# A change to a kernel

A Trainium2 kernel in raw Bass. Each change is traced through the code before it is run; then its result is given, and at the end why.

## The inputs

From the reference program:

~~~python
D_MODEL = 1024
BATCH = 1
SEQ = 1024
DEPTH = 1
D_MIX = D_MODEL
GLA_WIDTH = D_MIX // 2
GLA_HEADS = 4
GLA_DV = GLA_WIDTH // GLA_HEADS
GLA_DK = GLA_DV // 2
GLA_GATE_RANK = 16
GLA_TAU = 16.0
GLA_CHUNK = 16
DIFF_WIDTH = D_MIX - GLA_WIDTH
DIFF_HEADS = 4
DIFF_DV = DIFF_WIDTH // DIFF_HEADS
DIFF_DK = DIFF_DV // 2
Q_BLOCK = 128
REL_BUCKETS = 32
REL_MAX_DIST = 128
N_GROUPS = 4
EXPERTS_PER_GROUP = 8
N_EXPERTS = N_GROUPS * EXPERTS_PER_GROUP
TOP_K = 2
D_EXPERT = 512
ROW_BLOCK = 128
EPS = 1e-6
GLA_QK = GLA_HEADS * GLA_DK
GLA_V = GLA_HEADS * GLA_DV
DIFF_QK = DIFF_HEADS * 2 * DIFF_DK
DIFF_V = DIFF_HEADS * DIFF_DV
SPLIT_SIZES = (GLA_QK, GLA_QK, GLA_V, GLA_V, GLA_GATE_RANK, DIFF_QK, DIFF_QK, DIFF_V)
IN_COLS = 2 * GLA_QK + 2 * GLA_V + GLA_GATE_RANK + 2 * DIFF_QK + DIFF_V
kernel_name = 'hybrid_gla_diffattn_hiermoe'
_drawn_inputs = setup_inputs
def setup_inputs(seed: int = 0) -> dict:
    key = jax.random.key(seed)
    ks = jax.random.split(key, 24)
    f32 = jnp.float32
    def nrm(k, shape, scale):
        return jax.random.normal(k, shape, f32) * scale
    def gain(k, shape):
        return 1.0 + nrm(k, shape, 0.02)
    L = DEPTH
    return {
        'x': nrm(ks[0], (BATCH, SEQ, D_MODEL), 1.0),
        'rel_bias': nrm(ks[1], (REL_BUCKETS, DIFF_HEADS), 0.2),
        'norm1_g': gain(ks[2], (L, D_MODEL)),
        'w_in': nrm(ks[3], (L, D_MODEL, IN_COLS), D_MODEL ** -0.5),
        'gla_wa2': nrm(ks[4], (L, GLA_GATE_RANK, GLA_QK), GLA_GATE_RANK ** -0.5),
        'gla_ba': nrm(ks[5], (L, GLA_QK), 0.01),
        'gla_onorm_g': gain(ks[6], (L, GLA_DV)),
        'diff_qnorm_g': gain(ks[7], (L, DIFF_DK)),
        'diff_knorm_g': gain(ks[8], (L, DIFF_DK)),
        'diff_lq1': nrm(ks[9], (L, DIFF_DK), 0.1),
        'diff_lk1': nrm(ks[10], (L, DIFF_DK), 0.1),
        'diff_lq2': nrm(ks[11], (L, DIFF_DK), 0.1),
        'diff_lk2': nrm(ks[12], (L, DIFF_DK), 0.1),
        'diff_subln_g': gain(ks[13], (L, DIFF_DV)),
        'w_out': nrm(ks[14], (L, D_MIX, D_MODEL), D_MIX ** -0.5),
        'norm2_g': gain(ks[15], (L, D_MODEL)),
        'moe_wg': nrm(ks[16], (L, D_MODEL, N_GROUPS), D_MODEL ** -0.5),
        'moe_bg': nrm(ks[17], (L, N_GROUPS), 0.01),
        'moe_we': nrm(ks[18], (L, D_MODEL, N_EXPERTS), D_MODEL ** -0.5),
        'moe_be': nrm(ks[19], (L, N_EXPERTS), 0.01),
        'moe_w1': nrm(ks[20], (L, N_EXPERTS, D_MODEL, D_EXPERT), D_MODEL ** -0.5),
        'moe_w3': nrm(ks[21], (L, N_EXPERTS, D_MODEL, D_EXPERT), D_MODEL ** -0.5),
        'moe_w2': nrm(ks[22], (L, N_EXPERTS, D_EXPERT, D_MODEL), D_EXPERT ** -0.5),
    }
def setup_inputs(seed=0):
    import zlib
    import numpy as np
    out = dict(_drawn_inputs(seed))
    spreads = {}
    factors = {'gla_ba': 8.0,
     'gla_onorm_g': 10.887,
     'diff_knorm_g': 2.703,
     'diff_lq1': 3.679,
     'diff_lk1': 5.705,
     'diff_subln_g': 8.842,
     'moe_bg': 21.143,
     'moe_be': 13.865,
     'diff_lk2': 5.018,
     'norm2_g': 4.009}
    for name, (base, spread) in spreads.items():
        noise = np.random.default_rng([zlib.crc32(name.encode()), seed]).standard_normal(out[name].shape)
        drawn = base * np.exp(spread * noise) if base else spread * noise
        out[name] = jnp.asarray(drawn.astype(out[name].dtype))
    for name, factor in factors.items():
        out[name] = (out[name] * factor).astype(out[name].dtype)
    return out
~~~

## The kernel

This version passes the check below. Parts that the changes do not touch are left out, as marked.

~~~python
import math
from contextlib import ExitStack
import numpy as np
import concourse.bass as bass
from concourse import mybir
F32 = mybir.dt.float32
F32R = mybir.dt.float32r
BF16 = mybir.dt.bfloat16
U32 = mybir.dt.uint32
I32 = mybir.dt.int32
ALU = mybir.AluOpType
ACT = mybir.ActivationFunctionType
AX = mybir.AxisListType
P = 128
SEQ = 1024
D = 1024
T = SEQ // P
KD = D // P
# ... lines 19 to 32 left out
CAP = 96
MORE = -(-SEQ // CAP) - 1
REL = 3 * P
CW = 256
CHUNKS_E, WC = 6, 2048
# ... lines 38 to 40 left out
def buckets():
# ... lines 42 to 44 left out
    large = exact + (np.log(np.maximum(n, exact).astype(np.float32) / np.float32(exact))
                     / np.float32(math.log(MAX_DIST / exact)) * np.float32(BUCKETS - exact)).astype(np.int32)
    b = np.where(n < exact, n, np.minimum(large, BUCKETS - 1))
# ... lines 48 to 57 stand in the diff
    def sb(name, shape, dt=F32, kib=None):
        size = math.prod(shape[1:]) * mybir.dt.size(dt)
        size = -(-size // 32) * 32
        if kib is None:
            kib = at[0] / 1024
            at[0] += size
        assert kib * 1024 + size <= END * 1024, (name, kib, size)
        return nc.alloc_sbuf_tensor_at(f"{stage}_{name}", shape, dt, offset=int(kib * 1024))
# ... lines 66 to 68 left out
    def sem(name):
        sems.append(nc.alloc_semaphore(f"{stage}_{name}"))
        return sems[-1]
# ... lines 72 to 76 left out
def build(nc, a):
    with ExitStack() as top:
# ... lines 79 to 84 left out
        s = {
            "rel_dram": dram("rel_dram", [HD, REL]), "xn2_dram": dram("xn2_dram", [SEQ, D]),
# ... lines 87 to 102 left out
            "place": place("place", [P, NE, T]), "iota_slot": place("iota_slot", [P, CAP]),
            "counts": place("counts", [1, NE + 1], I32),
            "raw_pair": [[nc.alloc_sbuf_tensor_at(f"w_raw{u}{j}", [P, 2, WC], F32, offset=RAW_PAIRS[u][j] * 1024)
                          for j in range(3)] for u in range(2)],
            "raw_in": [[nc.alloc_semaphore(f"raw_in{u}{c}") for c in range(CHUNKS_E)] for u in range(2)],
        }
        with ExitStack() as c:
            tools = mem(nc, c, "main", top)
            front = stage_front(nc, a, s, tools)
            experts = stage_experts(nc, a, s, tools, front)
            with nc.Block() as block:
                @block.sync
                def _(sp):
                    front["sync"](sp)
                    experts["sync"](sp)
                @block.tensor
                def _(pe):
                    front["tensor"](pe)
# ... lines 121 to 133 left out
        with ExitStack() as c:
            experts["overflow"](mem(nc, c, "overflow", top)[2])
            nc.clear_and_free_semaphores([done for each in s["raw_in"] for done in each])
# ... lines 137 to 147 left out
N = HD * T
# ... lines 149 to 162 left out
def stage_front(nc, a, s, tools):
    sb, ps, sem = tools
# ... lines 165 to 235 left out
    before, ones = sb("before", [P, P], BF16, kib=19.5), sb("ones", [P, P], BF16, kib=19.75)
# ... lines 237 to 243 left out
    top_at, at = sb("top_at", [P, 8], U32, kib=223.6875), sb("at", [P, 2], kib=223.71875)
# ... lines 245 to 247 left out
    raw, wl, wh = s["slot_raw"], s["slot_low"], s["slot_high"]
# ... lines 249 to 268 left out
    w_high, w_low = sem("w_high"), sem("w_low")
# ... lines 270 to 294 left out
    g_scored, kdT_ready, chosen, g_o_mm = sem("g_scored"), sem("kdT_ready"), sem("chosen"), sem("g_o_mm")
    g_taken, state_ready = sem("g_taken"), sem("state_ready")
    g_squared, g_summed, g_rstd = sem("g_squared"), sem("g_summed"), sem("g_rstd")
    gated, g_normed = sem("gated"), sem("g_normed")
    turned_mm, o_high, o_low = sem("turned_mm"), sem("o_high_ready"), sem("o_low_ready")
    hxT_stored, part_done, out_done, added = sem("hxT_stored"), sem("part_done"), sem("out_done"), sem("added")
    h_squared, h_rstd = sem("h_squared"), sem("h_rstd_ready")
    normed = sem("normed")
    xn_out, h_out = [sem("xn_out0"), sem("xn_out1")], [sem("h_out0"), sem("h_out1")]
    logits_mm, logits_ready = sem("logits_mm"), sem("logits_ready")
    r_made, dve_step, pool_step = sem("route_made"), sem("dve_step"), sem("pool_step")
    gmax_ready, top_ready, member_ready = sem("gmax_ready"), sem("top_ready"), sem("member_ready")
# ... lines 307 to 312 stand in the diff
        dve.wait_ge(dve_step, own["dve"])
    def pool_then(pool, ins):
        own["pool"] += 1
        ins.then_inc(pool_step, 1)
        pool.wait_ge(pool_step, own["pool"])
# ... lines 318 to 362 left out
    first = [sum(groups[:n]) for n in range(N + 1)]
    def shares(dve, t):
        V = nc.vector
        dve.wait_ge(exps_ready, t + 1)
        if t >= 1:
            dve.wait_ge(weighed, t)
# ... lines 369 to 375 left out
    def total_counts():
        nc.vector.tensor_copy(counts[:, 0:NE], pc[0:1, :])
        nc.vector.tensor_reduce(counts[:, NE:NE + 1], pc[0:1, :], AX.X, ALU.max)
    def weights_of(pool, t):
# ... lines 380 to 384 left out
        nc.gpsimd.tensor_copy(rows[:, t, :, 5], weight[:]).then_inc(weighed, 1)
    def sync(sp):
# ... lines 387 to 393 left out
        sp.dma_start(g1[:], a["norm1_g"].to_broadcast([P, D])).then_inc(g1_in, 16)
# ... lines 395 to 445 left out
        def load_hx(t):
            if t >= 2:
                sp.wait_ge(h_out[t % 2], 16 * (t // 2))
# ... lines 449 to 466 left out
        sp.dma_start(g2[:], a["norm2_g"].to_broadcast([P, D])).then_inc(g2_in, 16)
        for n in range(1, T + 1):
            t = n - 1
            if RING <= n + 2 < T:
                load_tile(n + 2)
            elif n == RING + 3:
# ... lines 473 to 481 stand in the diff
            sp.dma_start(xn_rows[t], xn[:, t % 2, :]).then_inc(xn_out[t % 2], 16)
            if t + 2 < T:
                load_hx(t + 2)
    def tensor(pe):
# ... lines 486 to 499 left out
        def product(i, k):
# ... lines 501 to 505 left out
            if t == 0 and k % 4 == 0:
                pe.wait_ge(w_low, 2 * ch + k // 4 + 1)
            hi, lo = wh[ch % 2], wl[ch % 2]
# ... lines 509 to 585 left out
        def values(n):
            h, t = item(n)
            pe.wait_ge(wT_ready, first[n + 1])
# ... lines 589 to 594 left out
        def inner(n):
            u = n % 2
            pe.wait_ge(staged, n + 1)
            if n >= 1:
                pe.wait_ge(state_ready, n + 1)
                pe.wait_ge(g_taken, n)
# ... lines 601 to 613 left out
        def outer(n):
            u, i = n % 2, n % RING
            pe.wait_ge(chosen, n + 1)
            pe.wait_ge(state_ready, n + 1)
# ... lines 618 to 630 left out
            last.then_inc(g_o_mm, 1)
        def turn(kind, t, half=0):
            i = turn_of[kind, t, half]
            if kind == "g":
                pe.wait_ge(g_normed, t + 1)
            elif kind == "x":
                pe.wait_ge(added, 2 * t + half + 1)
# ... lines 638 to 642 left out
            elif i == 0:
                pe.wait_ge(wT_ready, first[N])
# ... lines 645 to 655 left out
        def out_products(t, kind):
            pe.wait_ge(o_low, lows_upto(turn_of[kind, t, 0]))
            if kind == "d":
                if t >= 1:
                    pe.wait_ge(added, 2 * t)
                else:
                    pe.wait_ge(exp_done[0], N)
            for half in range(2):
                if t == 0:
                    pe.wait_ge(w_low, 2 * 6 + 2 if half == 0 else 2 * 7 + (1 if kind == "d" else 2))
# ... lines 666 to 686 left out
        def count(t):
            if t == 0:
                pe.wait_ge(r_made, 3)
# ... lines 690 to 729 left out
        for m in range(STEPS):
# ... lines 731 to 746 left out
            for i in transposed_in.get(m, []):
                if m >= 2:
                    pe.wait_ge(wT_ready, first[m - 1])
# ... lines 750 to 772 left out
    def scalar(act):
# ... lines 774 to 778 left out
        def high(t):
            for j in range(2):
                act.wait_ge(transposed, 2 * t + j + 1)
                nc.scalar.copy(xh[:, 4 * j:4 * j + 4, t * P:(t + 1) * P],
                               pt_ahead[(2 * t + j) % 4]).then_inc(x_high, 1)
        def weight_high(ch, h):
# ... lines 785 to 788 left out
            if ch >= 6:
                nc.scalar.activation(dst, src, ACT.Copy, scale=out_gain[:, h:h + 1]).then_inc(w_high, 1)
            else:
                nc.scalar.copy(dst, src).then_inc(w_high, 1)
# ... lines 793 to 825 left out
        def exps(n):
            nk = (item(n)[1] + 1) * P
            for comp in range(2):
                act.wait_ge(max_ready[comp], n + 1)
                if comp == 0 and n >= 2:
                    act.wait_ge(w_transposed, first[n - 1])
# ... lines 832 to 836 left out
        def copies(n):
            if n >= 1:
                act.wait_ge(o_ready, n)
            for g in range(groups[n]):
                w = min(4, item(n)[1] + 1 - 4 * g)
                act.wait_ge(w_transposed, first[n] + g + 1)
                nc.scalar.copy(wT[:, 4 * g:4 * g + w, :], pt[:, 0:w, :]).then_inc(wT_ready, 1)
# ... lines 844 to 851 left out
        def make_factors(n):
            u, i = n % 2, n % RING
            act.wait_ge(arg_ready, n + 1)
            if n >= 2:
                act.wait_ge(state_ready, n)
# ... lines 857 to 863 left out
        def inner(n):
            act.wait_ge(g_scored, n + 1)
            if n >= 1:
                act.wait_ge(g_o_mm, n)
            nc.scalar.copy(kdT[:], gc[:, 0:2 * P].rearrange("p (j x) -> p j x", j=2)).then_inc(kdT_ready, 1)
        def outer(n):
            act.wait_ge(g_o_mm, n + 1)
            if n >= 1:
                act.wait_ge(g_normed, n)
# ... lines 873 to 875 left out
            last.then_inc(g_taken, 1)
            act.wait_ge(g_taken, n + 1)
# ... lines 878 to 880 left out
        def turned_high(kind, t):
# ... lines 882 to 885 left out
            nc.scalar.copy(oh[:, t % 2, k0:k0 + 4, :], tb[i % 2]).then_inc(o_high, 1)
        def store_hxT(t, half):
# ... lines 888 to 891 left out
            nc.scalar.copy(hxT[:, t % 2, 4 * half:4 * half + 4, :], tb[i % 2]).then_inc(hxT_stored, 1)
        def h_square(t, half):
            act.wait_ge(added, 2 * t + half + 1)
            w = slice(512 * half, 512 * half + 512)
            if t >= 1:
                act.wait_ge(h_squared, 2 * t - 1 + half)
            nc.scalar.activation(hsq[:, w], hx[:, t % 2, w], ACT.Square,
                                 accum_out=h_ss[:, half, t:t + 1]).then_inc(h_squared, 1)
# ... lines 900 to 920 left out
        nc.scalar.copy(glr_w[:, :, :, 0, :], glr_raw[:].unsqueeze(2).to_broadcast([P, KD, 4, GR])).then_inc(
            glr_high, 1)
        for i in range(T, AHEAD):
# ... lines 924 to 926 left out
            if name == "glr":
                act.wait_ge(unit_ready, i + 1)
                nc.scalar.copy(glrT[:, t * 512:t * 512 + 512], bank(i)[0:2 * GR, :]).then_inc(free_act, 1)
            elif name == "z":
# ... lines 931 to 935 left out
            elif name in NORMED:
# ... lines 937 to 971 left out
        for n in range(1, T + 1):
# ... lines 973 to 980 left out
            if n < T:
                for half in range(2):
                    h_square(n - 1, half)
# ... lines 984 to 989 stand in the diff
                    store_hxT(n - 1, half)
        route_exps(T - 1)
    def gpsimd(pool):
        def q_root(i):
# ... lines 994 to 997 left out
            pool_then(pool, nc.gpsimd.tensor_scalar(q_rs[:, m % 2, :], q_ss[:, m % 2, :], EPS * DDK, None, ALU.add))
            nc.gpsimd.tensor_tensor(q_rs[:, m % 2, :], q_rs[:, m % 2, :], s["minus_half"][:],
                                    ALU.pow).then_inc(q_rstd, 1)
        def o_root(n):
# ... lines 1002 to 1008 left out
            pool_then(pool, nc.gpsimd.tensor_tensor(o_rs[:, i:i + 1], o_rs[:, i:i + 1], s["minus_half"][:, 0:1],
# ... lines 1010 to 1018 left out
        for t in range(T):
            pool.wait_ge(squared, t + 1)
            pool_then(pool, nc.gpsimd.tensor_scalar(rs[:, t:t + 1], ss[:, t:t + 1], 1.0 / D, EPS, ALU.mult, ALU.add))
# ... lines 1022 to 1047 left out
        def g_root(n):
# ... lines 1049 to 1051 left out
            pool_then(pool, nc.gpsimd.tensor_scalar(g_rs[:], g_ss[:], EPS * GDV, None, ALU.add))
            nc.gpsimd.tensor_tensor(g_rs[:], g_rs[:], s["minus_half"][:, 0:HG], ALU.pow).then_inc(g_rstd, 1)
        def h_root(t):
            pool.wait_ge(h_squared, 2 * t + 2)
            pool_then(pool, nc.gpsimd.tensor_scalar(h_rs[:, t:t + 1], h_ss[:, 0, t:t + 1], h_ss[:, 1, t:t + 1],
# ... lines 1057 to 1062 stand in the diff
                pool.wait_ge(exps_ready, t)
            nc.gpsimd.tensor_scalar(minus_gmax[:], gmax[:], -1.0, None, ALU.mult).then_inc(minus_ready, 1)
            pool.wait_ge(member_ready, t + 1)
            nc.gpsimd.tensor_scalar(rows[:, t, :, 2], member[:, t % 2, :], -float(NONE), float(NONE), ALU.mult,
                                    ALU.add).then_inc(flagged, 1)
        pool.wait_ge(o_squared, N)
        nc.gpsimd.memset(ones[:], 1.0).then_inc(r_made, 1)
        nc.gpsimd.memset(before[:], 1.0).then_inc(r_made, 1)
        pool.wait_ge(r_made, 2)
        nc.gpsimd.affine_select(out=before[:], in_=before[:], compare_op=ALU.is_gt, fill=0.0, base=0,
                                pattern=[[1, P]], channel_multiplier=-1).then_inc(r_made, 1)
        for dst, pattern, base, mult in ((iota_e, [[1, NE]], 0, 0), (iota_t, [[P, T]], 0, 0),
                                         (iota_p, [[0, 1]], 0, 1), (iota_n, [[P, T]], 0, 1),
                                         (order, [[-1, NG]], NG, 0), (s["iota_slot"], [[1, CAP]], 0, 0)):
            nc.gpsimd.iota(dst[:], pattern=pattern, base=base, channel_multiplier=mult,
                           allow_small_or_imprecise_dtypes=True).then_inc(r_made, 1)
        g_root(0)
        pool.wait_ge(r_made, 9)
        nc.gpsimd.tensor_copy(rows[:, :, :, 0], iota_t[:].unsqueeze(2).to_broadcast([P, T, NE])).then_inc(r_made, 1)
        nc.gpsimd.tensor_copy(rows[:, :, :, 1], iota_p[:].unsqueeze(2).to_broadcast([P, T, NE])).then_inc(r_made, 1)
        for n in range(1, T + 1):
            if n >= 2:
                flags(n - 2)
# ... lines 1086 to 1095 stand in the diff
            dve.wait_ge(rstd_ready, t + 1)
            if t >= 2:
                dve.wait_ge(transposed, 2 * (t - 1))
            nc.vector.scalar_tensor_tensor(out=xs[:, t % 2, :], in0=x[:, t % 6, :], scalar=rs[:, t:t + 1],
                                           in1=g1[:], op0=ALU.mult, op1=ALU.mult).then_inc(scaled, 1)
        def low(t):
            for j in range(2):
                n = 2 * t + j
                dve.wait_ge(x_high, n + 1)
                hi = xh[:, 4 * j:4 * j + 4, t * P:(t + 1) * P]
                nc.vector.tensor_tensor(xl[:, 4 * j:4 * j + 4, t * P:(t + 1) * P], pt_ahead[n % 4],
                                        hi.bitcast(F32), ALU.subtract).then_inc(x_low, 1)
        def weight_low(ch, h):
            dve.wait_ge(w_high, 2 * ch + (h if ch < 7 else 1 - h) + 1)
            k = slice(4 * h, 4 * h + 4)
            hi = wh[ch % 2][:, k, :].bitcast(F32)
            if ch >= 6:
                nc.vector.scalar_tensor_tensor(out=wl[ch % 2][:, k, :], in0=raw[ch % 2][:, k, :],
                                               scalar=out_gain[:, h:h + 1], in1=hi, op0=ALU.mult,
                                               op1=ALU.subtract).then_inc(w_low, 1)
            else:
                nc.vector.tensor_tensor(wl[ch % 2][:, k, :], raw[ch % 2][:, k, :], hi,
                                        ALU.subtract).then_inc(w_low, 1)
# ... lines 1119 to 1139 left out
        def lam_part(stage_):
# ... lines 1141 to 1154 left out
            else:
                dve.wait_ge(lam_exp, 1)
                nc.vector.tensor_tensor(lexp[:, 0:1], lexp[:, 1:2], lexp[:, 0:1],
                                        ALU.subtract).then_inc(lam_step, 1)
# ... lines 1159 to 1170 left out
        def weights(n):
# ... lines 1172 to 1207 left out
        def scale_qk(n):
# ... lines 1209 to 1211 left out
            if n >= 2:
                dve.wait_ge(g_o_mm, n - 1)
# ... lines 1214 to 1223 left out
        def mask(n):
            dve.wait_ge(g_scored, n + 1)
            if n >= 1:
                dve.wait_ge(g_o_mm, n)
# ... lines 1228 to 1235 left out
        def carry(n):
            dve.wait_ge(g_o_mm, n + 1)
            for r in (0, 64):
                for p in range(2):
                    last = nc.vector.scalar_tensor_tensor(
                        out=state[r:r + 64, p, :], in0=state[r:r + 64, p, :],
                        scalar=ex[r:r + 64, n % 2, E_B, p, P - 1:P],
                        in1=gc[r:r + 64, p * 256 + 2 * r:p * 256 + 2 * r + P],
                        op0=ALU.mult, op1=ALU.add)
            last.then_inc(state_ready, 1)
# ... lines 1246 to 1248 left out
        def g_norm(n):
# ... lines 1250 to 1255 left out
            nc.vector.tensor_tensor(v, g_o[:].rearrange("p (o h) d -> p o h d", o=2), v,
                                    ALU.mult).then_inc(g_normed, 1)
        def turned_low(kind, t):
            i, k0 = turn_of[kind, t, 0], 0 if kind == "g" else 4
            dve.wait_ge(o_high, lows_upto(i))
            nc.vector.tensor_tensor(ol[:, t % 2, k0:k0 + 4, :], tb[i % 2], oh[:, t % 2, k0:k0 + 4, :].bitcast(F32),
                                    ALU.subtract).then_inc(o_low, 1)
        def add(t, half):
# ... lines 1264 to 1267 left out
            nc.vector.tensor_tensor(h, acc[half], h, ALU.add).then_inc(added, 1)
        def h_norm(t):
            dve.wait_ge(h_rstd, t + 1)
            if t >= 2:
                dve.wait_ge(xn_out[t % 2], 16 * (t // 2))
# ... lines 1273 to 1279 left out
        def route(t):
            V, i = nc.vector, t % 2
            dve.wait_ge(logits_ready, t + 1)
            if t == 0:
                dve.wait_ge(r_made, 9)
# ... lines 1285 to 1301 left out
            if t >= 2:
                dve.wait_ge(counted, t - 1)
                dve.wait_ge(flagged, t - 1)
# ... lines 1305 to 1347 left out
        nc.vector.tensor_tensor(glr_w[:, :, :, 1, :], glr_raw[:].unsqueeze(2).to_broadcast([P, KD, 4, GR]),
                                glr_w[:, :, :, 0, :].bitcast(F32), ALU.subtract).then_inc(glr_low, 1)
# ... lines 1350 to 1352 left out
        nc.vector.tensor_scalar(relf[:, 1:REL], relf[:, 1:REL], relf[:, 0:1], None,
                                ALU.subtract).then_inc(rel_step, 1)
# ... lines 1355 to 1358 left out
        for i in range(T, AHEAD):
# ... lines 1360 to 1372 left out
            if i == INDEX["dk", 3]:
# ... lines 1374 to 1376 left out
                dve_then(dve, nc.vector.tensor_tensor(minz[:], minz[:], absz[:], ALU.subtract))
# ... lines 1378 to 1389 left out
        for m in range(STEPS):
            if 1 <= m < N + 1:
                weights(m - 1)
# ... lines 1393 to 1404 left out
            if m == N - 1:
                exponents(0)
                dve_then(dve, nc.vector.memset(sc[:], 0.0))
                nc.vector.memset(state[:], 0.0).then_inc(state_ready, 1)
# ... lines 1409 to 1416 left out
        carry(0)
# ... lines 1418 to 1420 left out
        dve_then(dve, nc.vector.tensor_scalar(g2[:], g2[:], D ** 0.5, None, ALU.mult))
        dve.wait_ge(router_in, 16 * (4 + KD))
        nc.vector.scalar_tensor_tensor(out=wr[:], in0=wr[:], scalar=D ** 0.5,
                                       in1=g2T[:].unsqueeze(2).to_broadcast([P, KD, NG + NE]), op0=ALU.mult,
                                       op1=ALU.mult).then_inc(prepared, 1)
        for n in range(1, T + 1):
# ... lines 1427 to 1434 left out
            if n == T:
                shares(dve, n - 2)
            add(n - 1, 0)
            add(n - 1, 1)
            if n == T:
                position(n - 2)
# ... lines 1441 to 1449 stand in the diff
                g_norm(n)
                if n >= 2:
                    shares(dve, n - 2)
            logits(n - 1)
        route(T - 1)
# ... lines 1455 to 1464 stand in the diff
def load_chunk(sp, a, s, e, u, c):
    w = expert_weights(a, ("moe_w1", "moe_w2", "moe_w3")[c // 2], e - 1 if c in (2, 3) else e)
    sp.dma_start(s["raw_pair"][u][c // 2][:, c % 2, :], w.rearrange("p (c k) f -> p c (k f)", c=2)[:, c % 2, :]) \
        .then_inc(s["raw_in"][u][c], 16)
def chunks_of(e):
    return (2, 3) if isinstance(e, int) and e == NE else (0, 1, 4, 5) if isinstance(e, int) and e == 0 \
        else range(CHUNKS_E)
def stage_experts(nc, a, s, tools, front):
    sb, ps, sem = tools
    raw, raw_in = s["raw_pair"], s["raw_in"]
    banks, after = front["banks"], front["after"]
    small = [EXPERTS["small"]]
    def at(name, shape, dt=F32):
        return sb(name, shape, dt, kib=EXPERTS[name])
# ... lines 1479 to 1486 stand in the diff
    dest = [tiny(f"dest{u}", [CAP, 1], U32) for u in range(4)]
    wrow = [tiny(f"wrow{u}", [CAP, 1]) for u in range(4)]
# ... lines 1489 to 1495 stand in the diff
    hTh, hTl = at("hT_high", [P, KE, CAP], F32R), at("hT_low", [P, KE, CAP], F32R)
    y = [at(f"y{u}", [CAP, D]) for u in range(2)]
    o_xT_all, o_hT_all = at("o_xT", [P, KD, CAP]), at("o_hT", [P, KE, CAP])
    def four(bank):
        return bank.rearrange("p (j x) -> p j x", j=4)[:, :, 0:CAP]
    pid = banks["pid"][0:CAP, 0:NROUTE]
    px = [four(bank) for bank in banks["px"]]
    ph = [bank[0:CAP] for bank in banks["ph"]]
    pt = four(banks["pt"])
    py = [bank[0:CAP] for bank in banks["py"]]
# ... lines 1506 to 1521 left out
    def pick(q, e, n, u, src=None):
        places = place[:, bass.ds(e, 1), :].rearrange("p a t -> p (a t)") if src is None else src
        nc.vector.tensor_tensor(onehot[u][:], iota[:].unsqueeze(1).to_broadcast([P, T, CAP]),
                                places.unsqueeze(2).to_broadcast([P, T, CAP]),
# ... lines 1526 to 1549 left out
    def gather(pool, q, ids_ready, n, u):
        pool.wait_ge(ids_ready, n + 1)
        pool.sem_inc(q.passed, 1)
        nc.gpsimd.indirect_dma_start(xg[u][:], None, s["xn2_dram"],
                                     bass.IndirectOffsetOnAxis(token[u][:, 0:1], 0),
                                     bounds_check=bound["x"], oob_is_err=False).then_inc(q.xg_in[u], 16)
    def x_transposes(pe, q, n, u, arrived):
        pe.wait_ge(q.xg_in[u], arrived)
        for g in range(2):
            for j in range(4):
                last = nc.tensor.transpose(px[g][:, j, :], xg[u][:].rearrange(
                    "p (c k) -> p k c", k=KD)[:, 4 * g + j, :], ident[0:CAP, 0:CAP])
            last.then_inc(q.x_mm, 1)
    def h_transposes(pe, q, n):
        pe.wait_ge(q.hd, n + 1)
        for j in range(KE):
            last = nc.tensor.transpose(pt[:, j, :], hd[:].rearrange("p (c k) -> p k c", k=KE)[:, j, :],
                                       ident[0:CAP, 0:CAP])
# ... lines 1568 to 1579 left out
        nc.vector.tensor_tensor(hd[:], ph[1][:], sl[:], ALU.mult).then_inc(q.hd, 1)
    def weighted(act, q, g, u, v):
        nc.scalar.activation(y[u][:, g * 512:g * 512 + 512], py[g][:], ACT.Copy,
                             scale=wrow[v][:, 0:1]).then_inc(q.y_ready, 1)
# ... lines 1584 to 1590 stand in the diff
    hT_high, hT_low = sem("hT_high_ready"), sem("hT_low_ready")
    def number(e, c):
        if isinstance(e, int) and e in (0, NE):
            return {0: 0, 1: 1, 4: 2, 5: 3}[c] if e == 0 else CHUNKS_E * NE - 2 + (3, 2).index(c)
# ... lines 1595 to 1610 stand in the diff
        nc.vector.tensor_tensor(wl[slot(c, e)][:], raw[u][c // 2][:, c % 2, :], wh[slot(c, e)][:].bitcast(F32),
                                ALU.subtract).then_inc(w_low, 1)
    def sp_expert(sp, e, r, j, last, tail=False):
# ... lines 1614 to 1620 stand in the diff
        nc.tensor.matmul(out, x_hi, w_hi, start=start, stop=False)
        nc.tensor.matmul(out, x_hi, w_lo, start=False, stop=False)
        return nc.tensor.matmul(out, x_lo, w_hi, start=False, stop=stop)
    def gate(pe, e, c, u):
        pe.wait_ge(w_low, number(e, c) + 1)
        for k in range(KD // 2):
            w = slice(k * DE, (k + 1) * DE)
            kx = KD // 2 * (c % 2) + k
            last = product(ph[c // 4][:], xTh[u][:, kx, :], xTl[u][:, kx, :], wh[slot(c, e)][:, w],
                           wl[slot(c, e)][:, w], kx == 0, kx == KD - 1)
        last.then_inc(chunk_used, 1)
    def down(pe, e, c, first=2):
        pe.wait_ge(w_low, number(e, c) + 1)
        w_hi, w_lo = wh[slot(c, e)], wl[slot(c, e)]
        for k in range(KE // 2):
            kx = KE // 2 * (c % 2) + k
            for g in range(2):
                w = slice(k * D + g * 512, k * D + g * 512 + 512)
                last = product(py[g][:], hTh[:, kx, :], hTl[:, kx, :], w_hi[:, w], w_lo[:, w],
                               c == first and k == 0, c != first and k == KE // 2 - 1)
        last.then_inc(chunk_used, 1)
    def list_tokens(pe, e):
        pe.wait_ge(q.onehot, e + 1)
        if e == 0:
            pe.wait_ge(after["flagged"], T)
            pe.wait_ge(after["r_made"], 10)
            pe.wait_ge(after["g_taken"], T)
# ... lines 1648 to 1653 left out
    def list_weights(pe, e):
        if e == 0:
            pe.wait_ge(after["weighed"], T)
# ... lines 1657 to 1663 left out
    def pe_ids(pe, e, u):
        if some(e, 1):
            pe.wait_ge(q.row_ready, e)
        ids_mm(pe, q, e, e, u)
    def pe_x(pe, e, r, u):
        if some(e, 1):
            pe.wait_ge(xT_low, 2 * e)
        x_transposes(pe, q, e, u, 16 * (r + 1))
    def pe_expert(pe, e, r, j, last, tail=False):
        u = j % 2
        if isinstance(e, int) and e == 0:
# ... lines 1675 to 1697 left out
        if some(e, 2):
            pe.wait_ge(q.y_ready, 2 * e - 2)
        down(pe, e, 3 if tail else 2, first=3 if tail else 2)
        down(pe, e, 2 if tail else 3, first=3 if tail else 2)
# ... lines 1702 to 1705 left out
    def act_expert(act, e, r, j, last, tail=False):
        u = j % 2
        if some(e, 1):
            if not (tail or (isinstance(e, int) and e == 0)):
                high(act, e, r, u, 2)
            act.wait_ge(q.h_mm, e)
            nc.scalar.copy(hTh[:], pt[:]).then_inc(hT_high, 1)
# ... lines 1713 to 1720 stand in the diff
            silu(act, q)
            if some(e, 1):
# ... lines 1723 to 1729 stand in the diff
        if more:
            high(act, e + 1, pair(r, j, 1), 1 - u, 0)
        if some(e, 1):
            act.wait_ge(chunk_used, number(e, 2 if tail else 3) + 1)
            act.wait_ge(q.targets, 2 * e)
            if some(e, 3):
# ... lines 1736 to 1738 left out
        if more:
            high(act, e + 1, pair(r, j, 1), 1 - u, 1)
        if last and j == 3 and not tail:
            high(act, e + 1, pair(r, j, 1), 1 - u, 3)
            high(act, e + 1, pair(r, j, 1), 1 - u, 2)
    def act_x(act, e, u):
        for g in range(2):
            act.wait_ge(q.x_mm, 2 * e + g + 1)
            nc.scalar.copy(xTh[u][:, 4 * g:4 * g + 4, :], px[g][:]).then_inc(xT_high, 1)
    def dve_x(dve, e, u):
        for g in range(2):
            dve.wait_ge(xT_high, 2 * e + g + 1)
            nc.vector.tensor_tensor(xTl[u][:, 4 * g:4 * g + 4, :], px[g][:],
                                    xTh[u][:, 4 * g:4 * g + 4, :].bitcast(F32),
                                    ALU.subtract).then_inc(xT_low, 1)
    def dve_expert(dve, e, r, j, last, tail=False):
        u = j % 2
        if some(e, 1):
            dve.wait_ge(chunk_used, number(e - 1, 5) + 1)
            hidden(dve, q, e - 1)
            if not tail:
                low(dve, e, u, 2)
            dve.wait_ge(hT_high, e)
            nc.vector.tensor_tensor(hTl[:], pt[:], hTh[:].bitcast(F32), ALU.subtract).then_inc(hT_low, 1)
            low(dve, e, u, 2 if tail else 3)
        if tail:
            return
        low(dve, e, u, 4)
        if isinstance(e, int) and e == 0:
# ... lines 1768 to 1776 left out
        elif not (last and j >= 2):
            dve_targets(dve, e + 2, r + 1, (j + 2) % 4)
        if some(e, 1) and not (last and j == 3):
# ... lines 1780 to 1782 left out
        low(dve, e, u, 5)
        if not (last and j == 3):
            low(dve, e + 1, 1 - u, 0)
        if not last:
            pick(q, e + 4, e + 4, u)
        if not (last and j == 3):
            low(dve, e + 1, 1 - u, 1)
        else:
            low(dve, e + 1, 1 - u, 3)
# ... lines 1792 to 1800 left out
    def dve_ids(dve, e, r, j):
        if some(e, 2):
            dve.wait_ge(q.xg_in[j % 2], 16 * r)
        ids(dve, q, e, j % 2, j)
    def dve_targets(dve, e, r, j):
        if some(e, 4):
            dve.wait_ge(q.y_out[j % 2], 16 * (r - 1))
        targets(dve, q, e, j % 2, j)
    def pool_gather(pool, e, u):
        if some(e, 2):
            pool.wait_ge(q.x_mm, 2 * (e - 1))
        gather(pool, q, q.ids, e, u)
    def pool_expert(pool, e, r, j, last, tail=False):
# ... lines 1814 to 1816 left out
        if some(e, 1):
            if some(e, 2):
# ... lines 1819 to 1832 left out
    def sync(sp):
        for u in range(2):
            sp.wait_ge(q.xg_in[u], 16)
        for chunk in (2, 3, 4, 5):
            load_chunk(sp, a, s, 1, 1, chunk)
        over_experts(sp, sp_expert)
# ... lines 1839 to 1858 stand in the diff
        for e in range(2):
            pool_gather(pool, e, e)
            front["own"]["pool"] += 1
        front["weights"](pool, T - 1)
        pool_gather(pool, 2, 0)
        over_experts(pool, pool_expert)
        for u in range(2):
            pool.wait_ge(q.y_out[u], 16 * (NE // 2))
    def vector(dve):
        dve.wait_ge(after["h_squared"], 2 * T)
        for e in range(2):
# ... lines 1870 to 1877 stand in the diff
        over_experts(dve, dve_expert)
    def overflow(sem):
        o = Sems("o", sem, sem("pool_passed"))
# ... lines 1881 to 1885 left out
        def items(eng, item, skip):
            most = eng.value_load(counts[0:1, NE:NE + 1], min_val=0, max_val=SEQ)
            with eng.If(most > CAP):
                with eng.Fori(0, NE) as e:
                    count = eng.value_load(counts[0:1, bass.ds(e, 1)], min_val=0, max_val=SEQ)
                    with eng.Fori(0, MORE) as k:
                        n = MORE * e + k
                        with eng.If(count > CAP * (k + 1)):
# ... lines 1894 to 1903 left out
        def own(eng, n, *counted):
# ... lines 1905 to 1908 left out
        with ExitStack() as b:
            block = b.enter_context(nc.Block())
            @block.sync
            def _(sp):
# ... lines 1913 to 1917 left out
                items(sp, item, lambda eng, n: own(eng, n, *((w_in, 16) for w_in in o_w_in)))
            @block.tensor
            def _(pe):
                def item(pe, e, k, n):
# ... lines 1922 to 1934 left out
                    for g in range(2):
                        for kx in range(KE):
                            last = nc.tensor.matmul(py[g][:], o_hT_all[:, kx, :], raw[0][1][:, kx // 2, :].rearrange(
                                "p (k f) -> p k f", f=D)[:, kx % 2, g * 512:g * 512 + 512],
                                start=(kx == 0), stop=(kx == KE - 1))
                    last.then_inc(o_down, 1)
                items(pe, item, lambda eng, n: own(eng, n, (o.ids_mm, 1), (o.x_mm, 2), (o_gated, 2), (o.h_mm, 1),
                                                   (o_down, 1)))
            @block.scalar
            def _(act):
                def item(act, e, k, n):
                    for g in range(2):
                        act.wait_ge(o.x_mm, 2 * n + g + 1)
                        nc.scalar.copy(o_xT_all[:, 4 * g:4 * g + 4, :], px[g][:]).then_inc(o_xT, 1)
# ... lines 1949 to 1969 left out
            def _(dve):
# ... lines 1971 to 1975 left out
                nc.vector.memset(fresh[0:CAP * (MORE + 1) - SEQ, MORE - 1:MORE], 0.0).then_inc(starts, 1)
                dve.wait_ge(starts, 3)
                def item(dve, e, k, n):
                    dve.wait_ge(turn, n + 1)
                    nc.vector.tensor_tensor(shifted_place[:], place[:, bass.ds(e, 1), :].rearrange(
                        "p a t -> p (a t)"), list_start[:, bass.ds(k, 1)].to_broadcast([P, T]),
                        ALU.subtract).then_inc(shift, 1)
# ... lines 1983 to 2012 left out
~~~

## The check

Each version is built for the chip and then run in the instruction-level simulator with its race detector on. The run must end, and the outputs must be finite and agree with the reference within bounds. A version can fail by a data race, a semaphore race, a deadlock, NaN or inf, wrong values, a read of memory that it has not written, or a refusal by the build. The simulator fills memory that was never written with NaN and refuses most reads of bytes that still belong to an earlier tile.

## Change 1, to the kernel above

~~~diff
--- before.py
+++ after.py
@@ -48,10 +48,10 @@
     return (b[None, :] == np.arange(BUCKETS)[:, None]).astype(np.float32)
 MAP = {"dqT": 20, "dkT": 36, "dv": 52, "slot": 68, "xh": 132, "xl": 164,
        "slot_rows": 196, "place": 199, "iota_slot": 222, "counts": 222.375}
-RAW_PAIRS = ((200, 104, 152), (168, 120, 136))
+RAW_PAIRS = ((200, 104, 68), (168, 120, 136))
 EXPERTS = {"w_high1": 20, "w_high2": 28, "xT_high0": 36, "xT_high1": 39, "xT_low0": 42, "xT_low1": 45, "sl": 48,
            "hd": 50, "hT_high": 52, "hT_low": 53.5, "y0": 55, "o_hT": 59, "o_xT": 60.5, "onehot0": 64, "onehot1": 65.5,
-           "small": 67, "w_low1": 68, "w_low2": 76, "w_high0": 84, "w_low0": 92, "y1": 100, "xg0": 186, "xg1": 190}
+           "small": 67, "w_low1": 152, "w_low2": 160, "w_high3": 104, "w_low3": 112, "w_high0": 84, "w_low0": 92, "y1": 100, "xg0": 186, "xg1": 190}
 END = 223.9
 def mem(nc, c, stage, hold):
     at = [20 * 1024]
@@ -307,6 +307,18 @@
     minus_ready, exps_ready, counted = sem("minus_gmax_ready"), sem("route_exps_ready"), sem("counted")
     placed, shared, weighed, flagged = sem("placed"), sem("shared"), sem("weighed"), sem("flagged")
     own = {"dve": 0, "pool": 0}
+    xg = [sb(f"xg{i}", [CAP, D], kib=EXPERTS[f"xg{i}"]) for i in range(2)]
+    w_first = [[sb(f"w_{part}{i}", [P, WC], F32R, kib=EXPERTS[f"w_{part}{i}"]) for i in (1, 2)]
+               for part in ("high", "low")]
+    w_split_high, w_split_low = sem("w_high_ready"), sem("w_low_ready")
+    def first_high(act, c):
+        act.wait_ge(s["raw_in"][0][c], 16)
+        nc.scalar.copy(w_first[0][c][:], s["raw_pair"][0][0][:, c, :]).then_inc(w_split_high, 1)
+    def first_low(dve, c):
+        dve.wait_ge(w_split_high, c + 1)
+        dve.wait_ge(g_o_mm, T)
+        nc.vector.tensor_tensor(w_first[1][c][:], s["raw_pair"][0][0][:, c, :], w_first[0][c][:].bitcast(F32),
+                                ALU.subtract).then_inc(w_split_low, 1)
     def dve_then(dve, ins):
         own["dve"] += 1
         ins.then_inc(dve_step, 1)
@@ -473,9 +485,12 @@
                 for c in range(2):
                     load_chunk(sp, a, s, 0, 0, c)
             elif n == T:
-                sp.wait_ge(state_ready, T + 1)
-                for e, c in ((0, 4), (0, 5), (1, 0), (1, 1)):
-                    load_chunk(sp, a, s, e, e, c)
+                sp.wait_ge(g_o_mm, T)
+                for c in (0, 1):
+                    load_chunk(sp, a, s, 1, 1, c)
+                sp.wait_ge(added, 2 * T - 1)
+                for c in (4, 5):
+                    load_chunk(sp, a, s, 0, 0, c)
             sp.wait_ge(added, 2 * t + 2)
             sp.dma_start(h_rows[t], hx[:, t % 2, :]).then_inc(h_out[t % 2], 16)
             sp.wait_ge(normed, t + 1)
@@ -984,6 +999,9 @@
                 outer(n)
                 for half in range(2):
                     store_hxT(n - 1, half)
+                if n == T - 1:
+                    for c in range(2):
+                        first_high(act, c)
             else:
                 for half in range(2):
                     h_square(n - 1, half)
@@ -1057,6 +1075,8 @@
                                                     EPS * D, ALU.add, ALU.add))
             nc.gpsimd.tensor_tensor(h_rs[:, t:t + 1], h_rs[:, t:t + 1], s["minus_half"][:, 0:1],
                                     ALU.pow).then_inc(h_rstd, 1)
+        def clear_rows(u):
+            pool_then(pool, nc.gpsimd.memset(xg[u][:], 0.0))
         def flags(t):
             pool.wait_ge(gmax_ready, t + 1)
             if t >= 1:
@@ -1086,10 +1106,16 @@
             if n == T:
                 weights_of(pool, n - 2)
             h_root(n - 1)
+            if n == T - 1:
+                pool.wait_ge(g_o_mm, T)
+                clear_rows(0)
             if n < T:
                 g_root(n)
                 if n >= 2:
                     weights_of(pool, n - 2)
+            if n == T - 1:
+                pool.wait_ge(g_normed, T)
+                clear_rows(1)
         flags(T - 1)
     def vector(dve):
         def scale(t):
@@ -1441,9 +1467,12 @@
             if n < T:
                 if n + 1 < T:
                     scale_qk(n + 1)
-                carry(n)
+                if n + 1 < T:
+                    carry(n)
                 if n >= 2:
                     position(n - 2)
+                if n == T - 1:
+                    first_low(dve, 0)
             h_norm(n - 1)
             if n < T:
                 g_sum(n)
@@ -1455,10 +1484,11 @@
         last_positions()
     banks = {"pid": pm[0][:], "px": [pm[1][:], gc], "ph": [pt[:].rearrange("p j x -> p (j x)"), po[:]], "pt": pl,
              "py": acc}
-    after = {"g_taken": g_taken, "state_ready": state_ready, "g_normed": g_normed, "h_squared": h_squared,
-             "xn_out": xn_out, "h_out": h_out, "flagged": flagged, "weighed": weighed, "r_made": r_made, "pool_step": pool_step}
+    after = {"g_taken": g_taken, "g_normed": g_normed, "h_squared": h_squared,
+             "xn_out": xn_out, "h_out": h_out, "flagged": flagged, "weighed": weighed, "r_made": r_made, "g_o_mm": g_o_mm, "added": added, "pool_step": pool_step}
     return {"sync": sync, "tensor": tensor, "scalar": scalar, "gpsimd": gpsimd, "vector": vector, "banks": banks,
-            "after": after, "shares": shares, "total_counts": total_counts, "weights": weights_of, "pool_then": pool_then, "own": own}
+            "after": after, "shares": shares, "total_counts": total_counts, "weights": weights_of, "first_low": first_low, "own": own,
+            "xg": xg, "w_first": w_first, "w_split": (w_split_high, w_split_low)}
 def expert_weights(a, name, e):
     k = KE if name == "moe_w2" else KD
     return a[name][0][bass.ds(e, 1)].rearrange("a (p k) f -> (a p) k f", k=k)
@@ -1479,8 +1509,9 @@
     def tiny(name, shape, dt=F32):
         small[0] += 1 / 32
         return sb(name, shape, dt, kib=small[0] - 1 / 32)
-    wh = [at(f"w_high{i}", [P, WC], F32R) for i in range(3)]
-    wl = [at(f"w_low{i}", [P, WC], F32R) for i in range(3)]
+    wh, wl = [{i: at(f"w_{part}{i}", [P, WC], F32R) for i in (0, 3)} for part in ("high", "low")]
+    for mine, first in ((wh, front["w_first"][0]), (wl, front["w_first"][1])):
+        mine[1], mine[2] = first
     onehot = [at(f"onehot{u}", [P, T, CAP], BF16) for u in range(2)]
     row = [tiny(f"row{u}", [CAP, NROUTE]) for u in range(4)]
     token = [tiny(f"token{u}", [CAP, 1], U32) for u in range(2)]
@@ -1489,7 +1520,7 @@
     shifted_place = tiny("shifted_place", [P, T])
     list_start = sb("list_start", [P, MORE], kib=67.75)
     fresh = sb("fresh", [CAP, MORE], kib=67.8125)
-    xg = [at(f"xg{u}", [CAP, D]) for u in range(2)]
+    xg = front["xg"]
     xTh = [at(f"xT_high{u}", [P, KD, CAP], F32R) for u in range(2)]
     xTl = [at(f"xT_low{u}", [P, KD, CAP], F32R) for u in range(2)]
     sl, hd = at("sl", [CAP, DE]), at("hd", [CAP, DE])
@@ -1584,7 +1615,7 @@
     def some(n, k):
         return n >= k if isinstance(n, int) else True
     q = Sems("", sem, after["pool_step"])
-    w_high, w_low = sem("w_high_ready"), sem("w_low_ready")
+    w_high, w_low = front["w_split"]
     chunk_used = sem("chunk_used")
     list_mm, listed = sem("list_tokens_mm"), sem("listed")
     xT_high, xT_low = sem("xT_high_ready"), sem("xT_low_ready")
@@ -1595,16 +1626,18 @@
         return CHUNKS_E * e + c - 2
     def slot(c, e=None):
         if isinstance(e, int) and e == 0:
-            return {0: 1, 1: 2, 4: 0, 5: 2}[c]
+            return {0: 1, 1: 2, 4: 0, 5: 3}[c]
         return 2 if isinstance(e, int) and e == NE and c == 2 else (c + 1) % 3
     def high(act, e, r, u, c):
         act.wait_ge(raw_in[u][c], 16 * (r + u) if c in (2, 3) else 16 * (r + 1))
         n = number(e, c)
         if isinstance(e, int) and e == 0:
-            if c == 5:
-                act.wait_ge(chunk_used, 2)
+            if c == 4:
+                act.wait_ge(after["added"], 2 * T - 1)
+            elif c == 5:
+                act.wait_ge(after["added"], 2 * T)
         else:
-            act.wait_ge(chunk_used, n - 1 if isinstance(e, int) and (e, c) == (1, 1) else n - 2)
+            act.wait_ge(chunk_used, n - 3 if isinstance(e, int) and e == 1 and c < 3 else n - 2)
         nc.scalar.copy(wh[slot(c, e)][:], raw[u][c // 2][:, c % 2, :]).then_inc(w_high, 1)
     def low(dve, e, u, c):
         dve.wait_ge(w_high, number(e, c) + 1)
@@ -1614,7 +1647,9 @@
         if not some(e, 2):
             return
         for c in chunks_of(e):
-            if not (isinstance(e, int) and e == 2 and c in (2, 3)):
+            if isinstance(e, int) and e == 2 and c in (2, 3):
+                sp.wait_ge(chunk_used, 4)
+            else:
                 sp.wait_ge(w_low, number(e - 2, c) + 1)
             load_chunk(sp, a, s, e, j % 2, c)
     def product(out, x_hi, x_lo, w_hi, w_lo, start, stop):
@@ -1713,8 +1748,6 @@
             if not tail:
                 high(act, e, r, u, 3)
         if not tail:
-            if isinstance(e, int) and e == 0:
-                high(act, 0, r, u, 4)
             act.wait_ge(chunk_used, number(e, 1) + 1)
             if some(e, 1):
                 act.wait_ge(q.hd, e)
@@ -1723,7 +1756,8 @@
                 high(act, e, r, u, 4)
             if not (last and j == 3):
                 act_x(act, e + 1, 1 - u)
-            high(act, e, r, u, 5)
+            if some(e, 1):
+                high(act, e, r, u, 5)
             more = (0, 1) if not (last and j == 3) else ()
         else:
             more = ()
@@ -1839,20 +1873,15 @@
     def tensor(pe):
         for e in range(2):
             list_tokens(pe, e)
-        pe.wait_ge(after["state_ready"], T + 1)
         pe_x(pe, 0, 0, 0)
         over_experts(pe, pe_expert)
     def scalar(act):
-        for chunk in range(2):
+        for chunk in (4, 5):
             high(act, 0, 0, 0, chunk)
         act_x(act, 0, 0)
         over_experts(act, act_expert)
     def gpsimd(pool):
         set_bounds(pool)
-        pool.wait_ge(after["g_normed"], T)
-        pool.wait_ge(after["state_ready"], T + 1)
-        for u in range(2):
-            front["pool_then"](pool, nc.gpsimd.memset(xg[u][:], 0.0))
         for u in range(2):
             pool.wait_ge(after["xn_out"][u], 16 * (T // 2))
             pool.wait_ge(after["h_out"][u], 16 * (T // 2))
@@ -1870,8 +1899,8 @@
             pick(q, e, e, e)
         for e in range(2):
             list_token(dve, e)
-        for chunk in range(2):
-            low(dve, 0, 0, chunk)
+        dve.wait_ge(after["pool_step"], front["own"]["pool"] + 2)
+        front["first_low"](dve, 1)
         dve_x(dve, 0, 0)
         front["shares"](dve, T - 1)
         front["total_counts"]()
~~~

### Trace

1. Hunks, in order.
 - Map: `RAW_PAIRS[0][2]` moves from 152 to 68. `w_low1/2` move to 152/160. `w_high3`/`w_low3` appear at 104/112.
 - Front: `xg`, `w_first`, `w_high_ready`, `w_low_ready`, `first_high` and `first_low` are created there.
 - Sync at n = T: the waits become `g_o_mm` T for (1,0),(1,1), and `added` 2T-1 for (0,4),(0,5).
 - ACT at n = T-1: two `first_high`.
 - Pool: `clear_rows` 0 and 1 at n = T-1.
 - DVE: `carry(T-1)` dropped, `first_low(0)` added.
 - Exports: `state_ready` and `pool_then` go; `g_o_mm`, `added`, `first_low`, `xg`, `w_first` and `w_split` come.
 - Experts: `wh`/`wl` become dicts of four slots, and the `slot`, `high`, `sp_expert` and `act_expert` waits change.
 - Expert prologues: PE loses a wait, ACT starts with chunks 4 and 5, Pool loses its memsets, and DVE gets a `pool_step` wait and `first_low(1)`.

2. Bytes of the new map. A `WC` tile is 2048*4 = 8 KiB and a raw pair is 16 KiB.
 - `raw[0]` occupies 200-216, 104-120 and 68-84; `raw[1]` occupies 168-184, 120-136 and 136-152.
 - Splits: 20-36 (high 1, 2), 152-168 (low 1, 2), 84-100 (slot 0), 104-120 (slot 3). `y1` is 100-104 and `xg` is 186-194.
 - The only overlap inside the expert stage is slot 3 with `raw[0][1]`, which holds chunks 2 and 3. `chunks_of(0)` is (0, 1, 4, 5), so expert 0 does not fill it; expert 2 does.
 - That load is now behind `sp.wait_ge(chunk_used, 4)`. Expert 0's numbers are 0, 1, 2, 3 for chunks 0, 1, 4, 5, so the fourth use is chunk 5 in slot 3. The overlap is ordered.

3. Slot reuse in `high`.
 - (1,0): n = 4, slot 1, last used by number 0; `n - 3` = 1 is right.
 - (1,1): n = 5, slot 2, last used by number 1; it waits for 2.
 - (1,2): n = 6, slot 0, last used by number 2; it waits for 3.
 - (1,3): n = 7, slot 1, last used by number 4; `n - 2` = 5.
 - (1,4): n = 8, slot 2, last used by number 5; it waits for 6.
 - Later chunks keep a period of three, so `n - 2` holds.

4. Counts of `w_high_ready`. ACT increments through `first_high(0)`, `first_high(1)`, `high(0,4)`, `high(0,5)`, giving 1 to 4 and matching number + 1. The removed calls for chunks 4 and 5 in `act_expert` are the ones moved to the prologue. On DVE, `first_low(0)`, `first_low(1)`, then `low(0,4)` and `low(0,5)` give the same four. No number is doubled.

5. Does dropping `carry(T-1)` strand a wait? `state_ready` counts 1 from the memset, then one per carry, and now ends at T. The printed waits in `inner` and `outer` ask n + 1, at most T; `make_factors` asks n. The T + 1 waits on sync, PE and Pool are removed with it. Nothing printed still asks for T + 1.

6. Can the front's new waits form a cycle?
 - Pool at n = T-1 waits `g_o_mm` T before `g_root(T-1)`. That count needs PE's `outer(T-1)`, hence `chosen` T and `state_ready` T. `h_root(T-2)` has been issued already, and `g_root(T-1)` serves a normalisation that follows `outer(T-1)`.
 - `clear_rows(1)` waits `g_normed` T. That needs `g_root(T-1)`, which is earlier on Pool.
 - DVE's `first_low(0)` needs ACT's `first_high(0)`, behind `outer(T-1)` and `store_hxT(T-2)`. The printed waits of those are on `g_o_mm`, on `g_normed` T-1, and on adds already issued by DVE.
 - No cycle appears here.

7. Are early writes safe against front buffers? `added` 2T-1 follows half 0 of the last output product, and 2T follows half 1; that fits slot 0 and slot 3. The lines placing the front's tail buffers in 20-36, 152-168 and 168-194 are left out, so this ordering cannot be settled from print. It carries no finding.

8. Next comes the DVE prologue:
 `dve.wait_ge(after["pool_step"], front["own"]["pool"] + 2)`
 Its number is fixed when the vector program is written. What adds to `own["pool"]`? `pool_then` does, and so does the prologue loop after each of the first two gathers. `gather` itself does `pool.sem_inc(q.passed, 1)`, and `Sems("", sem, after["pool_step"])` makes that the same semaphore.

9. Take Pool written before vector, the order in which both stages define and return their functions. Let F be the steps of the front, including the two `clear_rows`.
 - The Pool expert prologue adds 2 for gathers 0 and 1, then `front["weights"](pool, T - 1)` adds W steps, perhaps zero. `own["pool"]` is then F + 2 + W.
 - The DVE threshold is therefore F + 4 + W, counting the two gathers a second time.

10. Who supplies the last two counts? After the weights, Pool's next increments are `pool_gather(2, 0)` and a later gather in `over_experts`. Gather 2 first does `pool.wait_ge(ids_ready, n + 1)` with n = 2, so it needs three `ids`.
 - The DVE prologue before the wait handles only e = 0 and 1, through `list_token`. Later ids come from `dve_ids`, called from the expert loop after this wait.
 - Gather 2 also waits `x_mm` 2, which expert 0's transposes can supply, but ids 3 cannot arrive.
 - Separately, the weights of tile T-1 consume `shares(dve, T - 1)`, which DVE issues two lines after the wait. The wait inside `weights_of` is left out, though `shared` and `weighed` exist for that exchange.
 - DVE waits on Pool and Pool waits on DVE, on every schedule.

11. The call order of the last engine blocks (lines 121 to 133) is left out. Were vector written before Pool, `own["pool"]` would be 0 and the threshold 2, met early by the front's steps. The wait would then order nothing. `first_low(1)` has its own waits on `w_split_high` 2 and `g_o_mm` T, so no race would follow from that alone. The outcome thus depends on that order, and the printed definitions favour Pool first.

12. Remaining places.
 - PE's dropped `state_ready` wait protected `gc` against `carry(T-1)`, which is gone. ACT's last read of `gc` is covered by `g_taken` T in `list_tokens`.
 - The Pool memset of `xg` is SBUF only, so it is legal; the Trainium skill's GPSIMD page says consecutive Pool instructions are no barrier between cores, and `pool_then` waits after each memset.
 - `first_high` and `first_low` read and write SBUF with legal operands.

13. Weighing. The ring of steps 9 and 10 is certain once Pool is written first, and it is met at the expert prologue, before any output row is written by the experts. The unseen front placements of step 7 are only possible races. The forecast is a hang with DVE stuck on `pool_step`. If the hidden order is the other one, the version likely passes, its riskiest access then being `w_low2` at 160-168, guarded by `dve.wait_ge(g_o_mm, T)`.

Verdict before the run: it deadlocks (chance of passing: 35 in 100).

### Result

The version deadlocked.

~~~text
DeadlockException: Deadlock detected!
simulate(): machine quiescent with 13 timeline(s) still parked — deadlock:
  Core 0: PL waits for DVE, DVE waits for PL.
  The program has branches, so an instruction said to be still to come may never run.
  Core 0: PL is stuck at I-7372 (TensorCopy, kernel.py:393): main_shared (Sem230) is 7 and must be >= 8. DVE I-9216 (TensorScalarPtr, kernel.py:386) would add 1, but comes 9 instructions after I-9201, where DVE is stuck.
  Core 0: DVE is stuck at I-9201 (EventSemaphore, just before kernel.py:320): main_pool_step (Sem222) is 104 and must be >= 110. PL I-7372 (TensorCopy, kernel.py:393) would add 1, but PL is stuck at it; 25 more inst
~~~

## Trying a fix

Steps 9 and 10 found it: DVE stands at 104 of 110, Pool at `shared` 7 of 8. The cut message's numbers fit F = 102 and likely W = 4. The repair must supply the count recorded after the second gather, 104, keeping the wait.

~~~diff
--- before.py
+++ after.py
@@ -1889,4 +1889,5 @@
             pool_gather(pool, e, e)
             front["own"]["pool"] += 1
+        front["own"]["gathered"] = front["own"]["pool"]
         front["weights"](pool, T - 1)
         pool_gather(pool, 2, 0)
@@ -1900,5 +1901,5 @@
         for e in range(2):
             list_token(dve, e)
-        dve.wait_ge(after["pool_step"], front["own"]["pool"] + 2)
+        dve.wait_ge(after["pool_step"], front["own"]["gathered"])
         front["first_low"](dve, 1)
         dve_x(dve, 0, 0)
~~~

Pool reached 104 while DVE was parked, so the recorded threshold is met without `shares(dve, T - 1)`; DVE then issues it and frees Pool. The threshold 110 shows that Pool is written before vector, so the new key exists in time. Later `pool_step` increments follow the counted ones. The remaining risk is a race that the deadlock hid, among the moved tiles whose front neighbours are left out; the slot and chunk counts hold on recounting. Chance of passing: 80 in 100.

The patched version passed the check.

The run confirms that the lower threshold ends the deadlock with the wait kept; the patched version was not run on a chip. Nothing of the change is given up: DVE still waits for the two `q.passed` increments, which Pool makes just ahead of the DMAs of its first two gathers. The lines that define `Sems` are left out, so that these increments count on `pool_step` is inferred from its call. That F is 102 and W is 4 rests on the left-out weight steps. The mark is stored after the two gathers' steps and before the weights, so it holds whatever those numbers are.

## Why change 1 failed

Rule, from the code and the message: a wait must not demand increments that stand behind work the waiting engine issues later. Before the change the printed DVE prologue called `low(dve, 0, 0, chunk)`, whose printed wait is on `w_high`, so no Pool count stood between those calls and `shares`.

A chip should hang too: these are plain semaphore waits, and the Trainium skill's page "Debugging Trainium Hangs" lists unsatisfiable waits as a cause.

The trace in hindsight. The forecast of the trace was right, and steps 8 to 10 decided it. Step 10 is false in "two lines after the wait": `first_low`, `dve_x`, then `shares`, so three. It also says gather 2 "first" waits for ids, but `pool_gather` waits for `x_mm` before it calls `gather`. Step 6 is false in giving `outer` and `store_hxT` a printed wait on adds: that wait is in `h_square`, the waits of `store_hxT` are left out, and `outer` also waits on ACT's own `g_taken`. The ring that step 10 adds with "Separately" is the one met first; Pool never reached gather 2. The threshold of 110 settles the order left open in step 11: Pool's steps were counted before the wait was written. Step 9's W, "perhaps zero", is likely 4. Step 7, step 9's order in which the expert stage returns its functions, step 10's account of ids, step 11's "no race would follow", and step 13's "before any output row is written" rest on left-out lines. On step 11: Pool's gathers follow its waits on `xn_out` and `h_out`, so the `pool_step` wait may be what orders `w_low2` behind those stores. The gather 2 ring goes with the lowered threshold; the placements of step 7 are unchanged in the patched version, which passed.

To carry over. When a wait takes its threshold from a counter kept while the program is written, check which steps the threshold covers, those of any added constant included, and whether any of them needs work the waiting engine issues after the wait.
